# A change to a kernel

A Trainium2 kernel in raw Bass. Each change is traced through the code before it is run; then its result is given, and at the end why.

## The inputs

From the reference program:

~~~python
D_MODEL = 1024
BATCH = 1
SEQ = 256
DEPTH = 2
N_EVEN = (DEPTH + 1) // 2
N_ODD = DEPTH // 2
EPS = 1e-6
ATTN_WIDTH = D_MODEL // 2
CONV_WIDTH = D_MODEL // 2
DA_HEADS = 4
DA_HEAD_DIM = ATTN_WIDTH // (2 * DA_HEADS)
DA_V_DIM = 2 * DA_HEAD_DIM
Q_BLOCK = 128
CONV_KERNEL = 31
CONV_GROUPS = 8
AB_IN_WIDTH = 3 * ATTN_WIDTH + 2 * CONV_WIDTH
HGRN_HEADS = 8
HGRN_KDIM = D_MODEL // HGRN_HEADS
HGRN_VDIM = D_MODEL // HGRN_HEADS
HGRN_CHUNK = 32
HGRN_IN_WIDTH = 4 * D_MODEL
FFN_DENSE = 2816
N_EXPERTS = 8
TOP_K = 2
FFN_EXPERT = 3584
kernel_name = 'hybrid_diffattn_conformer_hgrn2_moe'
_drawn_inputs = setup_inputs
def setup_inputs(seed: int = 0) -> dict:
    key = jax.random.key(seed)
    ks = jax.random.split(key, 22)
    def normal(k, shape, scale):
        return jax.random.normal(k, shape, jnp.float32) * scale
    def gain(k, shape):
        return 1.0 + normal(k, shape, 0.02)
    return {
        'x': normal(ks[0], (BATCH, SEQ, D_MODEL), 1.0),
        'mix_norm': gain(ks[1], (DEPTH, D_MODEL)),
        'ffn_norm': gain(ks[2], (DEPTH, D_MODEL)),
        'ab_w_in': normal(ks[3], (N_EVEN, D_MODEL, AB_IN_WIDTH), D_MODEL ** -0.5),
        'ab_w_out': normal(ks[4], (N_EVEN, ATTN_WIDTH + CONV_WIDTH, D_MODEL), (ATTN_WIDTH + CONV_WIDTH) ** -0.5),
        'da_q_gain': gain(ks[5], (N_EVEN, DA_HEAD_DIM)),
        'da_k_gain': gain(ks[6], (N_EVEN, DA_HEAD_DIM)),
        'da_lambda': normal(ks[7], (N_EVEN, 4, DA_HEAD_DIM), 0.1),
        'da_subln': gain(ks[8], (N_EVEN, DA_V_DIM)),
        'conv_dw': normal(ks[9], (N_EVEN, CONV_KERNEL, CONV_WIDTH), CONV_KERNEL ** -0.5),
        'conv_dw_bias': normal(ks[10], (N_EVEN, CONV_WIDTH), 0.01),
        'conv_gn_gain': gain(ks[11], (N_EVEN, CONV_WIDTH)),
        'conv_gn_bias': normal(ks[12], (N_EVEN, CONV_WIDTH), 0.01),
        'hgrn_w_in': normal(ks[13], (N_ODD, D_MODEL, HGRN_IN_WIDTH), D_MODEL ** -0.5),
        'hgrn_lb_logits': normal(ks[14], (N_ODD, HGRN_HEADS * HGRN_KDIM), 0.5),
        'hgrn_norm': gain(ks[15], (N_ODD, D_MODEL)),
        'hgrn_w_out': normal(ks[16], (N_ODD, D_MODEL, D_MODEL), D_MODEL ** -0.5),
        'ffn_w_in': normal(ks[17], (N_EVEN, D_MODEL, 2 * FFN_DENSE), D_MODEL ** -0.5),
        'ffn_w_out': normal(ks[18], (N_EVEN, FFN_DENSE, D_MODEL), FFN_DENSE ** -0.5),
        'moe_router': normal(ks[19], (N_ODD, D_MODEL, N_EXPERTS), D_MODEL ** -0.5),
        'moe_w_in': normal(ks[20], (N_ODD, N_EXPERTS, D_MODEL, 2 * FFN_EXPERT), D_MODEL ** -0.5),
        'moe_w_out': normal(ks[21], (N_ODD, N_EXPERTS, FFN_EXPERT, D_MODEL), FFN_EXPERT ** -0.5),
    }
def setup_inputs(seed=0):
    import zlib
    import numpy as np
    out = dict(_drawn_inputs(seed))
    spreads = {}
    factors = {'da_k_gain': 9.224,
     'conv_dw_bias': 3.763,
     'conv_gn_gain': 13.393,
     'conv_gn_bias': 26.574,
     'hgrn_norm': 28.762,
     'da_subln': 6.353,
     'ffn_norm': 6.685}
    for name, (base, spread) in spreads.items():
        noise = np.random.default_rng([zlib.crc32(name.encode()), seed]).standard_normal(out[name].shape)
        drawn = base * np.exp(spread * noise) if base else spread * noise
        out[name] = __import__('jax').numpy.asarray(drawn.astype(out[name].dtype))
    for name, factor in factors.items():
        out[name] = (out[name] * factor).astype(out[name].dtype)
    return out
~~~

## The kernel

This version passes the check below. Parts that the changes do not touch are left out, as marked.

~~~python
import math
from contextlib import ExitStack
import concourse.bass as bass
from concourse import mybir
ALU = mybir.AluOpType
ACT = mybir.ActivationFunctionType
AX = mybir.AxisListType
F32 = mybir.dt.float32
F32R = mybir.dt.float32r
BF16 = mybir.dt.bfloat16
I8 = mybir.dt.int8
I32 = mybir.dt.int32
P = 128
T = 256
TT = T // P
D = 1024
KC = D // P
UC = 256
UNIT = KC * UC
OC = UNIT // D
R = 6
S = 3
# ... lines 23 to 26 left out
TAPS = 31
PE_TAPS = 6
HH = 8
NE = 8
CAP = 128
LAM_INIT = 0.8 - 0.6 * math.exp(-0.3 * 0)
NEG = -1.0e30
U_AB_IN, N_AB_IN = 0, 10
U_AB_OUT, N_OUT = 10, 4
U_FFN = 14
FFN_STEPS = 11
# ... lines 38 to 45 stand in the diff
C_MIX, C_FFN, C_HN, C_LB, C_DWB, C_GG, C_GB, C_SUB, C_QG, C_KG = 0, 16, 32, 40, 48, 52, 56, 60, 61, 62
N_PAR = 63
LEVELS = [1, 2, 4, 8, 16, 32, 64]
PAIRS = 4
O_BANK = (7, 6, 0, 1)
GROUPS = PAIRS * (HH // 2) * TT
def build(nc, A, out):
    with ExitStack() as ctx:
        def sb(name, shape, dt=F32):
            return ctx.enter_context(nc.sbuf_tensor(name, shape, dt))
        def sem(name):
            return ctx.enter_context(nc.semaphore(name))
        bank = ctx.enter_context(nc.psum_tensor("bank", [P, 8, 512], F32))
        raw = sb("raw", [P, R, UNIT])
        w_h = sb("w_h", [P, S, UNIT], F32R)
        w_l = sb("w_l", [P, S, UNIT], F32R)
# ... lines 62 to 65 left out
        ident = sb("ident", [P, P])
# ... lines 67 to 69 left out
        before = sb("before", [P, P])
        slot_no = sb("slot_no", [P, 2, P])
# ... lines 72 to 81 left out
        ident_h = sb("ident_h", [P, P], BF16)
# ... lines 83 to 102 left out
        key_t, qry_t, val_n, lf_h, lf_l, att, dq, dk, decay, lb = phase([
            ("key_t", [P, HH, T], F32), ("qry_t", [P, HH, T], F32), ("val_n", [P, TT, D], F32),
            ("lf_h", [P, TT, D], F32R), ("lf_l", [P, TT, D], F32R), ("att", [P, HH, 3, P], F32),
            ("dq", [P, 2, 512], F32), ("dk", [P, 2, 512], F32), ("decay", [P, 2, 512], F32), ("lb", [P, 5, HH], F32)])
        (gain_row, x_g, x_b, logit_t, logit, pick, rank, comb, sel, scat, hs_h, hs_l, m_silu, m_act, ma_h, ma_l,
         y_h, y_l) = phase([
            ("gain_row", [P, D], F32), ("x_g", [P, TT, D], F32), ("x_b", [P, 3, TT, D], BF16), ("logit_t", [NE, T], F32),
# ... lines 110 to 118 stand in the diff
            return key_t[:, 2 * j:2 * j + 2, :].rearrange("p a t -> p (a t)")
        def o_inv(j):
            return qry_t[:, 2 * j:2 * j + 2, :].rearrange("p a t -> p (a t)")
        def o_nrm(j):
            return (dq, dk)[j // 2][:, j % 2, :]
        log_f = att[:, :, 0:2, :].rearrange("p h a t -> p h (a t)")
        w_in = [sem(f"w_in{i}") for i in range(R)]
        w_high, w_used = sem("w_high"), sem("w_used")
        w_low, w_low_pool = sem("w_low"), sem("w_low_pool")
        x_in, par_in, lam_in, rout_in, gain_in = sem("x_in"), sem("par_in"), sem("lam_in"), sem("rout_in"), sem("gain_in")
        par_in_pool = sem("par_in_pool")
        par_t, par_cp = sem("par_t"), sem("par_cp")
        const, dve_const = sem("const"), sem("dve_const")
        n_sq, n_ln, n_rs, n_xn, n_t, n_high, n_low = (sem(f"n_{k}") for k in "sq ln rs xn t high low".split())
        o_part, x_add = sem("o_part"), sem("x_add")
        lam_d, lam_e, sub_g, lb_d = sem("lam_d"), sem("lam_e"), sem("sub_g"), sem("lb_d")
        c_s, c_g, c_y, c_diag, c_pe, c_sum = (sem(k) for k in "c_s c_g c_y c_diag c_pe c_sum".split())
        qk_raw, qk_sq, qk_ms, qk_ln, qk_rs, q_n, v_cp = (sem(k) for k in "qk_raw qk_sq qk_ms qk_ln qk_rs q_n v_cp".split())
        s_sc, s_mx, s_nm, s_ex, s_rc, s_p0, s_w = (sem(k) for k in "s_sc s_mx s_nm s_ex s_rc s_p0 s_w".split())
        a_t, a_wt, a_o, a_sq, a_ms, a_ln, a_rs, a_of, a_h, a_l = (sem(f"a_{k}") for k in "t wt o sq ms ln rs of h l".split())
        g_m, g_c, g_sq, g_v, g_ln, g_rs, g_n, g_s, g_h, g_l = (sem(f"g_{k}") for k in "m c sq v ln rs n s h l".split())
        f_silu, f_mul, f_high, f_low = (sem(f"f_{k}") for k in "silu mul high low".split())
        hg_ev, hg_d, hg_ln, hg_t, hg_h, hg_l, hg_gg, hg_z = (sem(f"hg_{k}") for k in "ev d ln t h l gg z".split())
        hd, hd_cp, sp_d, sp_e, sp_m, sp_k, sp_s, sp_c0, sp_c1 = (sem(k) for k in "hd hd_cp sp_d sp_e sp_m sp_k sp_s sp_c0 sp_c1".split())
        o_o, o_sq, o_ms, o_ln, o_rs, o_n, o_g, o_h, o_l = (sem(f"o_{k}") for k in "o sq ms ln rs n g h l".split())
# ... lines 144 to 150 stand in the diff
            return w.rearrange("(c p) f -> p c f", p=P)
        def out_rows(w):
            return w.rearrange("(s c p) d -> s p c d", p=P, c=OC)
        ab_in, ab_out = in_cols(A["ab_w_in"][0]), out_rows(A["ab_w_out"][0])
# ... lines 155 to 163 stand in the diff
            return g + 1 - len([n for n in range(g + 1) if n >= GROUPS - 8 and n % 2 == 0])
        def wait_split(eng, u0, rounds=0):
            if POOL_FROM <= u0 < POOL_TO:
                eng.wait_ge(w_low_pool, u0 - POOL_FROM + 1)
            elif u0 < POOL_FROM:
                eng.wait_ge(w_low, u0 + 1)
            else:
                eng.wait_ge(w_low, u0 + 1 - (POOL_TO - POOL_FROM) + R * rounds)
        def level_of(t, g, li):
# ... lines 173 to 178 stand in the diff
            if u0 >= R:
                wait_split(sp, u0 - R, rounds)
            sp.dma_start(view(raw, u0 % R), src).then_inc(w_in[u0 % R], 16)
        def split_high(act, u0, rounds=0):
            act.wait_ge(w_in[u0 % R], 16 * (u0 // R + 1) + 16 * rounds)
            if u0 >= S:
                act.wait_ge(w_used, u0 - S + 1 + R * rounds)
            act.activation(w_h[:, u0 % S, :], raw[:, u0 % R, :], ACT.Copy).then_inc(w_high, 1)
        def split_low(eng, u0, rounds=0):
            eng.wait_ge(w_high, u0 + 1 + R * rounds)
            eng.tensor_tensor(w_l[:, u0 % S, :], raw[:, u0 % R, :], w_h[:, u0 % S, :],
                              ALU.subtract).then_inc(w_low_pool if POOL_FROM <= u0 < POOL_TO else w_low, 1)
        block = ctx.enter_context(nc.Block())
        def param_rows(eng, done, *rows):
            for src, at in rows:
                v = src.rearrange("l (c p) -> (l c) p", p=P)
                eng.dma_start(par_rows[at:at + v.shape[0], :], v).then_inc(done, 16)
        @block.gpsimd
        def _(pool):
            made = [0]
            def step(ins):
                made[0] += 1
                ins.then_inc(const, 1)
                pool.wait_ge(const, made[0])
# ... lines 203 to 246 left out
            for n, h in enumerate(LEVELS):
                nb = P // (2 * h)
# ... lines 249 to 297 left out
        def _(sp):
            for tt in range(TT):
                sp.dma_start(x[:, tt, :], A["x"][0, tt * P:(tt + 1) * P, :]).then_inc(x_in, 16)
            sp.wait_ge(const, n_const["rows"])
            with nc.allow_non_contiguous_dma(reason="small parameters, loaded once"):
                sp.dma_start(dw_rows[0:TAPS * 4, :], A["conv_dw"].rearrange("o k (c p) -> (o k c) p", p=P)).then_inc(par_in, 16)
# ... lines 304 to 314 left out
            with sp.Fori(0, 4) as j:
                for k in (0, 1):
                    u0 = U_FFN + 5 + 3 * k
                    ffn_ab(u0, j * 2 + (2 + k), j)
                    load(sp, u0 + 2, as_out, ffn_out[j * 2 + (1 + k)], j)
            ffn_ab(U_FFN + 29, 10)
            load(sp, U_FFN + 31, as_out, ffn_out[9])
            load(sp, U_FFN + 32, as_out, ffn_out[10])
            for i in range(N_HG_IN):
                load(sp, U_HG_IN + i, as_in, hg_in[:, :, HG_ORDER[i]:HG_ORDER[i] + UC])
# ... lines 325 to 365 stand in the diff
            def norm_scale(n):
                dve.wait_ge(n_rs, n + 1)
                for tt in range(TT):
                    dve.tensor_scalar(xn[:, tt, :], x[:, tt, :], n_stat[:, n, 2, tt:tt + 1], None, ALU.mult).then_inc(n_xn, 1)
            def norm_low(n, col):
                for j in range(4):
                    dve.wait_ge(n_high, 8 * n + 2 * j + 2)
                    b = j if n == 3 else 4 + j
                    for c in range(2):
                        dve.scalar_tensor_tensor(out=h_l[:, 2 * j + c, :], in0=bank[:, b, c * T:(c + 1) * T],
                                                 scalar=par[:, col + 2 * j + c:col + 2 * j + c + 1], in1=h_h[:, 2 * j + c, :],
                                                 op0=ALU.mult, op1=ALU.subtract).then_inc(n_low, 1)
            def residual(units):
                for tt in range(TT):
                    if tt == 0:
                        dve.wait_ge(o_part, {U_FFN: 1, U_HG_IN: 2, U_MOE: 3}[units])
                    else:
                        dve.wait_ge(w_used, units)
                    for half in range(2):
                        v = x[:, tt, half * 512:(half + 1) * 512]
                        dve.tensor_tensor(v, bank[:, 4 + 2 * tt + half, :], v, ALU.add).then_inc(x_add, 1)
# ... lines 387 to 406 left out
            def conv_taps(i, first, end):
                if first == 0:
# ... lines 409 to 412 left out
                    first = 1
# ... lines 414 to 629 left out
            done = [0]
            def step(ins):
                done[0] += 1
                ins.then_inc(r_d, 1)
                dve.wait_ge(r_d, done[0])
# ... lines 635 to 638 left out
            dve.tensor_copy(logit_t[:], bank[0:NE, 4, 0:T]).then_inc(r_lc, 1)
            dve.wait_ge(r_lg, 1)
            step(dve.tensor_copy(logit[:, 0, :, :], bank[:, 5, 0:TT * NE].rearrange("p (a e) -> p a e", a=TT)))
            for k in range(2):
                src, sl = logit[:, 2 * k + 0, :, :] if k == 0 else logit[:, 3, :, :], logit[:, 4 + k, :, :]
# ... lines 644 to 652 left out
            step(dve.tensor_tensor(logit[:, 6, :, :], logit[:, 4, :, :], logit[:, 5, :, :], ALU.add))
            n_const["sel"] = done[0]
            dve.wait_ge(r_e, 1)
            step(dve.tensor_scalar(pick[:, 6, :], pick[:, 5, :], 1.0, None, ALU.add))
            step(dve.reciprocal(pick[:, 7, :], pick[:, 6, :]))
            step(dve.tensor_tensor(pick[:, 8, :], pick[:, 5, :], pick[:, 7, :], ALU.mult))
            step(dve.tensor_tensor(logit[:, 7, :, :], logit[:, 4, :, :], wide(pick[:, 7, :]), ALU.mult))
# ... lines 660 to 744 stand in the diff
                moe_round(1)
        @block.scalar
        def _(act):
            act.wait_ge(const, n_const["rows"])
# ... lines 749 to 915 left out
            for i in range(N_HG_IN - 1):
                act.wait_ge(w_used, U_HG_IN + i + 1)
                src = bank[:, (U_HG_IN + i) % 2, :].rearrange("p (a t) -> p a t", a=2)
# ... lines 919 to 952 left out
            act.wait_ge(w_used, U_HG_OUT)
            for j in range(4):
                if j == 3:
                    act.activation(gate_t[:, HH - 2:HH, :], bank[:, 2, :].rearrange("p (a t) -> p a t", a=2), ACT.Silu).then_inc(hg_ev, 1)
                    split_high(act, U_HG_OUT + 2)
                act.wait_ge(o_g, j + 1)
                act.activation(h_h[:, 2 * j:2 * j + 2, :], o_nrm(j).rearrange("p (a t) -> p a t", a=2), ACT.Copy).then_inc(o_h, 1)
            for u in range(U_HG_OUT, U_MOE - 1):
                split_high(act, u + 3)
            norm_sums(3)
            split_high(act, U_MOE + 2)
            norm_high(3, C_FFN + 8)
            for part in range(2):
                for tt in range(TT):
                    act.wait_ge(x_gain, 2 * part + tt + 1)
# ... lines 968 to 1023 stand in the diff
            with act.If(over > 0):
                moe_round(1)
        @block.tensor
        def _(pe):
            def three(o, a_high, a_low, b_high, b_low, start, stop):
                pe.matmul(o, a_high, b_high, start=start, stop=False, skip_group_check=True)
                pe.matmul(o, a_high, b_low, start=False, stop=False, skip_group_check=True)
                return pe.matmul(o, a_low, b_high, start=False, stop=stop, skip_group_check=True)
# ... lines 1032 to 1035 left out
            def unit_to_features(u0, b, rounds=0, norm=None):
                wait_split(pe, u0, rounds)
                wh, wl = as_in(w_h, u0 % S), as_in(w_l, u0 % S)
                for mch in range(2):
                    f = slice(mch * P, (mch + 1) * P)
                    for c in range(KC):
                        if norm is not None and mch == 0:
                            pe.wait_ge(n_low, KC * norm + c + 1)
                        last = three(bank[:, b, mch * T:(mch + 1) * T], wh[:, c, f], wl[:, c, f], h_h[:, c, :], h_l[:, c, :],
                                     c == 0, c == KC - 1)
                last.then_inc(w_used, 1)
            def unit_to_tokens(u0, b, midway=None):
                wait_split(pe, u0)
                wh, wl = as_in(w_h, u0 % S), as_in(w_l, u0 % S)
# ... lines 1050 to 1057 left out
            def unit_out(u0, ah, al, first, last_unit, rounds=0, midway=None):
                wait_split(pe, u0, rounds)
                wh, wl = as_out(w_h, u0 % S), as_out(w_l, u0 % S)
# ... lines 1061 to 1106 left out
            for b in range(6):
# ... lines 1108 to 1111 left out
                for g in range(n):
# ... lines 1113 to 1115 left out
                    last = pe.matmul(bank[:, 2 + b, g * w + qt * P:g * w + (qt + 1) * P], ident_b[:], mask_b[:], start=False, stop=True,
                                     skip_group_check=True)
# ... lines 1118 to 1122 left out
            for c in range(2):
                for k in range(PE_TAPS):
                    first = TAPS - PE_TAPS + k
# ... lines 1126 to 1134 left out
            for b in range(2):
                for h in (2 * b, 2 * b + 1):
                    pe.wait_ge(a_wt, h + 1)
                    o = (h % 2) * T
                    pe.matmul(bank[:, 6 + b, o:o + T], v_n[:, 0, h * P:(h + 1) * P], w_t[:, h, 0:T], start=True, stop=False,
                              skip_group_check=True)
# ... lines 1141 to 1168 left out
            def ffn_body(s0, j, b):
                nb = 1 - b
# ... lines 1171 to 1236 left out
            def head_outputs(j):
# ... lines 1238 to 1241 left out
                for h in (2 * j, 2 * j + 1):
                    o = (h % 2) * T
                    pe.matmul(bank[:, O_BANK[j], o:o + T], val_n[:, 0, h * P:(h + 1) * P], att[:, h, 0:2, :], start=True, stop=False,
                              skip_group_check=True)
# ... lines 1246 to 1277 left out
            for c in range(KC):
                pe.wait_ge(n_low, KC * 3 + c + 1)
                three(bank[0:NE, 4, 0:T], router_h[:, c, :], router_l[:, c, :], h_h[:, c, :], h_l[:, c, :], c == 0, False)
                last = pe.matmul(bank[0:NE, 4, 0:T], router_l[:, c, :], h_l[:, c, :], start=False, stop=c == KC - 1,
                                 skip_group_check=True)
            last.then_inc(r_lt, 1)
            pe.wait_ge(r_lc, 1)
            for tt in range(TT):
                last = pe.transpose(bank[:, 5, tt * NE:(tt + 1) * NE], logit_t[:, tt * P:(tt + 1) * P], ident[0:NE, 0:NE])
            last.then_inc(r_lg, 1)
            pe.wait_ge(r_d, n_const["sel"])
            s0, s1 = logit[:, 6, 0, :], logit[:, 6, 1, :]
            pe.matmul(bank[:, 4, 0:NE], before[:], s0, start=True, stop=True)
            pe.matmul(bank[:, 4, NE:2 * NE], ones[:], s0, start=True, stop=False)
# ... lines 1292 to 1381 stand in the diff
            over = pe.value_load(flag[0:1, 0:1], min_val=0, max_val=1)
            with pe.If(over > 0):
                moe_round(1)
_INS = ['x', 'mix_norm', 'ffn_norm', 'ab_w_in', 'ab_w_out', 'da_q_gain', 'da_k_gain', 'da_lambda', 'da_subln',
# ... lines 1386 to 1400 left out
~~~

## The check

Each version is built for the chip and then run in the instruction-level simulator with its race detector on. The run must end, and the outputs must be finite and agree with the reference within bounds. A version can fail by a data race, a semaphore race, a deadlock, NaN or inf, wrong values, a read of memory that it has not written, or a refusal by the build. The simulator fills memory that was never written with NaN and refuses most reads of bytes that still belong to an earlier tile.

## Change 1, to the kernel above

~~~diff
--- before.py
+++ after.py
@@ -38,8 +38,11 @@
 U_HG_IN, N_HG_IN = U_FFN + 3 * FFN_STEPS, 16
 U_HG_OUT = U_HG_IN + N_HG_IN
 U_MOE = U_HG_OUT + N_OUT
-MOE_STEPS = 14
-MOE_UNITS = 3 * MOE_STEPS
+MC = 512
+KH = KC // 2
+MOE_STEPS = 7
+STEP_UNITS = 6
+MOE_UNITS = NE * MOE_STEPS * STEP_UNITS
 AB_ORDER = [1536, 2048, 1792, 2304, 0, 256, 512, 768, 1024, 1280]
 HG_ORDER = [1024 + 256 * i for i in range(4)] + [256 * i for i in range(4)] \
     + [3072 + 256 * i for i in range(3)] + [2048 + 256 * i for i in range(4)] + [3072 + 256 * 3]
@@ -110,9 +113,9 @@
             ("logit", [P, 12, 2, NE], F32), ("pick", [P, 12, 2], F32),
             ("rank", [P, TT * (NE + 1)], F32),
             ("comb", [P, TT * (NE + 1)], F32),
-            ("sel", [P, 2, P], BF16), ("scat", [P, T], F32R),
-            ("hs_h", [P, KC, P], F32R), ("hs_l", [P, KC, P], F32R), ("m_silu", [P, UC], F32), ("m_act", [P, UC], F32),
-            ("ma_h", [P, 2, UC], F32R), ("ma_l", [P, 2, UC], F32R), ("y_h", [P, D], F32R), ("y_l", [P, D], F32R)])
+            ("sel", [P, 2, TT, P], BF16), ("scat", [P, T], F32R),
+            ("hs_h", [P, 2, KC, P], F32R), ("hs_l", [P, 2, KC, P], F32R), ("m_silu", [P, MC], F32), ("m_act", [P, MC], F32),
+            ("ma_h", [P, 2, MC], F32R), ("ma_l", [P, 2, MC], F32R), ("y_h", [P, D], F32R), ("y_l", [P, D], F32R)])
         diag = w_t[:].rearrange("p h (a t) -> p (h a) t", t=P)
         gate_t = xn[:].rearrange("p a (b t) -> p (a b) t", t=T)
         def o_sqs(j):
@@ -144,7 +147,7 @@
         r_high, r_low, r_lt, r_lc, r_lg, r_d, r_e, r_rank, r_flag = (sem(f"r_{k}") for k in "high low lt lc lg d e rank flag".split())
         x_gain, x_part = sem("x_gain"), sem("x_part")
         m_sel, m_gat, m_pt, m_scat, m_hh, m_hl = (sem(f"m_{k}") for k in "sel gat pt scat hh hl".split())
-        m_si, m_mul, m_t, m_ah, m_al, m_yh, m_yl, m_sc, m_add = (sem(f"m_{k}") for k in "si mul t ah al yh yl sc add".split())
+        m_si, m_mul, m_t, m_ah, m_al, m_yh, m_yl, m_sc, m_add, m_o = (sem(f"m_{k}") for k in "si mul t ah al yh yl sc add o".split())
         stored = sem("stored")
         n_const = {}
         def in_cols(w):
@@ -155,9 +158,11 @@
         ffn_in, ffn_out = in_cols(A["ffn_w_in"][0]), out_rows(A["ffn_w_out"][0])
         hg_in, hg_out = in_cols(A["hgrn_w_in"][0]), out_rows(A["hgrn_w_out"][0])
         FFN_UP = FFN_STEPS * UC
-        MOE_UP = MOE_STEPS * UC
+        MOE_UP = MOE_STEPS * MC
         def as_in(t, slot):
             return t[:, slot, :].rearrange("p (c f) -> p c f", c=KC)
+        def as_half(t, slot):
+            return t[:, slot, :].rearrange("p (c f) -> p c f", c=KH)
         def as_out(t, slot):
             return t[:, slot, :].rearrange("p (c d) -> p c d", c=OC)
         def second(g):
@@ -173,6 +178,18 @@
             return t[:, g % 2, :].rearrange("p (a l t) -> p a l t", a=2, l=2)[:, :, li, :]
         def half_of(v, h, half):
             return v.rearrange("p a (b s r) -> p a b s r", s=2, r=h)[:, :, :, half, :]
+        def moe_experts(r, body, fori):
+            u, n0 = U_MOE + r * MOE_UNITS + 4, r * NE
+            s0 = n0 * MOE_STEPS
+            def expert(e, at, rounds, parity, last):
+                for j in range(MOE_STEPS):
+                    body(e=e, n=e + n0, j=j, s=e * MOE_STEPS + (s0 + j), u0=u + (at * MOE_STEPS + j) * STEP_UNITS, rounds=rounds,
+                         hb=parity, b=(parity + j) % 2, first=at == 0, last=last)
+            expert(0, 0, 0, 0, False)
+            with fori(0, (NE - 2) // 2) as pair:
+                for h in range(2):
+                    expert(pair * 2 + (1 + h), 1 + h, pair * (2 * MOE_STEPS), 1 - h, False)
+            expert(NE - 1, NE - 1, 0, 1, True)
         def last_scores(g):
             return g if g // 8 == 3 and g % 2 == 0 and g >= 26 else g - 1
         def load(sp, u0, view, src, rounds=0):
@@ -325,41 +342,33 @@
             for i in range(N_OUT):
                 load(sp, U_HG_OUT + i, as_out, hg_out[i])
             w1, w2 = A["moe_w_in"][0], A["moe_w_out"][0]
-            def moe_a(u0, e, step, rounds):
-                load(sp, u0, as_in, in_cols(w1[e])[:, :, bass.ds(step * UC, UC)], rounds)
-            def moe_b(u0, e, step, rounds):
-                load(sp, u0, as_in, in_cols(w1[e])[:, :, bass.ds(step * UC + MOE_UP, UC)], rounds)
-            def moe_c(u0, e, step, rounds):
-                load(sp, u0, as_out, out_rows(w2[e])[step], rounds)
-            def expert(u, e, nxt, rounds):
-                moe_b(u + 3, e, 1, rounds)
-                moe_c(u + 4, e, 0, rounds)
-                with sp.Fori(0, 6) as j:
-                    for k in (0, 1):
-                        moe_a(u + 5 + 3 * k, e, j * 2 + (2 + k), rounds + j)
-                        moe_b(u + 6 + 3 * k, e, j * 2 + (2 + k), rounds + j)
-                        moe_c(u + 7 + 3 * k, e, j * 2 + (1 + k), rounds + j)
-                moe_c(u + 41, e, 13, rounds)
-                moe_a(u + 42, nxt, 0, rounds)
-                moe_b(u + 43, nxt, 0, rounds)
-                moe_a(u + 44, nxt, 1, rounds)
+            def moe_pair(u0, e, step, rounds):
+                for up in range(2):
+                    for half in range(2):
+                        src = in_cols(w1[e])[:, half * KH:(half + 1) * KH, up * MOE_UP + step * MC:up * MOE_UP + (step + 1) * MC]
+                        load(sp, u0 + 2 * up + half, as_half, src, rounds)
+            def moe_rows(u0, e, step, rounds):
+                for half in range(2):
+                    load(sp, u0 + half, as_out, out_rows(w2[e])[2 * step + half], rounds)
+            def moe_body(e, n, j, s, u0, rounds, hb, b, first, last):
+                end = last and j == MOE_STEPS - 1
+                if not end:
+                    moe_pair(u0, e if j < MOE_STEPS - 1 else e + 1, (j + 1) % MOE_STEPS, rounds)
+                moe_rows(u0 if end else u0 + 4, e, j, rounds)
             def moe_round(r):
-                u = U_MOE + r * NE * MOE_UNITS
-                with sp.Fori(0, NE - 1) as e:
-                    expert(u, e, e + 1, e * 7)
-                expert(u, NE - 1, 0, 7 * (NE - 1))
-            moe_a(U_MOE, 0, 0, 0)
-            moe_b(U_MOE + 1, 0, 0, 0)
-            moe_a(U_MOE + 2, 0, 1, 0)
+                moe_pair(U_MOE + r * MOE_UNITS, 0, 0, 0)
+                moe_experts(r, moe_body, sp.Fori)
             moe_round(0)
             sp.wait_ge(r_flag, 1)
             over = sp.value_load(flag[0:1, 0:1], min_val=0, max_val=1)
             with sp.If(over > 0):
                 moe_round(1)
-            for tt in range(TT):
-                sp.wait_ge(m_add, over * (4 * (NE + 1)) + (4 * NE + 3 + 2 * tt))
-                sp.dma_start(out[0, tt * P:(tt + 1) * P, :], x[:, tt, :]).then_inc(stored, 16)
-            sp.wait_ge(stored, 16 * TT)
+            for half in range(2):
+                for tt in range(TT):
+                    v = slice(half * 512, (half + 1) * 512)
+                    sp.wait_ge(m_add, over * (4 * NE) + (4 * NE - 3 + 2 * half + tt))
+                    sp.dma_start(out[0, tt * P:(tt + 1) * P, v], x[:, tt, v]).then_inc(stored, 16)
+            sp.wait_ge(stored, 16 * 4)
         @block.vector
         def _(dve):
             dve.memset(eps[:], EPS).then_inc(dve_const, 1)
@@ -660,85 +669,95 @@
             step(dve.tensor_tensor(logit[:, 8, :, :], logit[:, 5, :, :], wide(pick[:, 8, :]), ALU.mult))
             step(dve.memset(comb[:], 0.0))
             step(dve.memset(rank[:], -1.0))
-            step(dve.tensor_tensor(comb[:].rearrange("p (a e) -> p a e", a=TT)[:, :, 1:], logit[:, 7, :, :], logit[:, 8, :, :], ALU.add))
+            step(dve.tensor_tensor(comb[:].rearrange("p (a e) -> p a e", a=TT)[:, :, 0:NE], logit[:, 7, :, :], logit[:, 8, :, :], ALU.add))
             dve.wait_ge(r_rank, 1)
             step(dve.scalar_tensor_tensor(out=logit[:, 9, :, :], in0=bank[:, 4, 0:TT * NE].rearrange("p (a e) -> p a e", a=TT), scalar=1.0,
                                           in1=logit[:, 6, :, :], op0=ALU.add, op1=ALU.mult))
             step(dve.tensor_scalar(rank[:].rearrange("p (a e) -> p a e", a=TT)[:, :, 0:NE], logit[:, 9, :, :], -1.0, None, ALU.add))
-            dve.memset(pick[:, 11, :], 0.0).then_inc(m_add, 1)
-            def choose(e, r, n):
+            def choose(e, r, b):
                 for tt in range(TT):
-                    dve.tensor_scalar(sel[:, tt, :], slot_no[:, r, :], rank[:, bass.ds(e + tt * (NE + 1), 1)], None,
+                    dve.tensor_scalar(sel[:, b, tt, :], slot_no[:, r, :], rank[:, bass.ds(e + tt * (NE + 1), 1)], None,
                                       ALU.is_equal).then_inc(m_sel, 1)
-            def residual_part(e, tt, n):
+            def residual_part(e, n, tt, half, bk, done):
+                dve.wait_ge(m_sc, n * 4 + done)
+                v = x[:, tt, half * 512:(half + 1) * 512]
+                dve.scalar_tensor_tensor(out=v, in0=bank[:, bk, :], scalar=comb[:, bass.ds(e + tt * (NE + 1), 1)], in1=v,
+                                         op0=ALU.mult, op1=ALU.add).then_inc(m_add, 1)
+            def residual_tile(e, n, tt):
                 for half in range(2):
-                    dve.wait_ge(m_sc, n * 4 + (2 * tt + half + 1))
-                    v = x[:, tt, half * 512:(half + 1) * 512]
-                    dve.scalar_tensor_tensor(out=v, in0=bank[:, 5 + half, :], scalar=comb[:, bass.ds(e + tt * (NE + 1), 1)], in1=v,
-                                             op0=ALU.mult, op1=ALU.add).then_inc(m_add, 1)
-            def gather_low(n):
-                for j in range(2):
-                    dve.wait_ge(m_hh, n * 2 + (j + 1))
-                    dve.tensor_tensor(hs_l[:, 4 * j:4 * j + 4, :], bank[:, 5 + j, :].rearrange("p (c t) -> p c t", c=4),
-                                      hs_h[:, 4 * j:4 * j + 4, :], ALU.subtract).then_inc(m_hl, 1)
-            def moe_mul(g, b):
-                dve.wait_ge(m_si, g + 1)
-                dve.tensor_tensor(m_act[:], m_silu[:], bank[:, b, UC:2 * UC], ALU.mult).then_inc(m_mul, 1)
-            def moe_low(g, b):
-                dve.wait_ge(m_ah, g + 1)
-                dve.tensor_tensor(ma_l[:, b, :], bank[:, 2, 0:UC], ma_h[:, b, :], ALU.subtract).then_inc(m_al, 1)
-            def moe_step(u, k, gs, rounds, last=False):
-                moe_mul(gs, (1 + k) % 2)
-                split_low(dve, u + 6 + 3 * k, rounds)
-                split_low(dve, u + 7 + 3 * k, rounds)
-                moe_low(gs, (1 + k) % 2)
-                if last:
-                    moe_mul(gs + 1, k % 2)
-                split_low(dve, u + 8 + 3 * k, rounds)
+                    residual_part(e, n, tt, half, 5 + half, 2 * tt + half + 1)
+            def gather_low(n, b):
+                for i in range(2):
+                    dve.wait_ge(m_hh, n * 2 + (i + 1))
+                    dve.tensor_tensor(hs_l[:, b, 4 * i:4 * i + 4, :], bank[:, 5 + i, :].rearrange("p (c t) -> p c t", c=4),
+                                      hs_h[:, b, 4 * i:4 * i + 4, :], ALU.subtract).then_inc(m_hl, 1)
+            def moe_mul(s):
+                dve.wait_ge(m_si, s + 1)
+                dve.tensor_tensor(m_act[:], m_silu[:], bank[:, 1, :], ALU.mult).then_inc(m_mul, 1)
+            def moe_low(s, b):
+                dve.wait_ge(m_ah, s + 1)
+                dve.tensor_tensor(ma_l[:, b, :], bank[:, 2, :], ma_h[:, b, :], ALU.subtract).then_inc(m_al, 1)
+            def out_low(n, i):
+                dve.wait_ge(m_yh, n * 2 + (i + 1))
+                dve.tensor_tensor(y_l[:, i * 512:(i + 1) * 512], bank[:, 3 + i, :],
+                                  y_h[:, i * 512:(i + 1) * 512], ALU.subtract).then_inc(m_yl, 1)
+            def mul_after(s, u0, rounds):
+                dve.wait_ge(w_used, u0 + 1 + R * rounds)
+                if not (isinstance(s, int) and s == 0):
+                    dve.wait_ge(m_t, s)
+                moe_mul(s)
+            def moe_body(e, n, j, s, u0, rounds, hb, b, first, last):
+                final, end = last and j == MOE_STEPS - 2, last and j == MOE_STEPS - 1
+                if end:
+                    return
+                if j == 0 and not first:
+                    for i in range(2):
+                        out_low(n - 1, i)
+                if j == 4 and not last:
+                    gather_low(n + 1, 1 - hb)
+                split_low(dve, u0 + 3, rounds)
+                moe_low(s, b)
+                if j in (1, 2) and not first:
+                    residual_tile(e - 1, n - 1, j - 1)
+                split_low(dve, u0 + 4, rounds)
+                if j == 3 and not last:
+                    if not first:
+                        dve.wait_ge(m_pt, n)
+                    choose(e + 1, turn[0], 1 - hb)
+                split_low(dve, u0 + 5, rounds)
+                mul_after(s + 1, u0 + 3, rounds)
+                split_low(dve, u0 + 6, rounds)
+                if final:
+                    moe_low(s + 1, 1 - b)
+                split_low(dve, u0 + 7, rounds)
+                if not final:
+                    split_low(dve, u0 + 8, rounds)
+            turn = [0]
             def moe_round(r):
-                u = U_MOE + r * NE * MOE_UNITS
-                g0 = r * NE * MOE_STEPS
-                n0 = r * (NE + 1)
+                turn[0] = r
+                u = U_MOE + r * MOE_UNITS
+                n0, s0 = r * NE, r * NE * MOE_STEPS
                 if r:
                     dve.wait_ge(m_pt, n0)
-                choose(0, r, n0)
+                choose(0, r, 0)
                 if r == 0:
                     step(dve.tensor_reduce(pick[:, 9, 0:1], bank[:, 4, TT * NE:(TT + 1) * NE], AX.X, ALU.max))
                     step(dve.tensor_scalar(pick[:, 10, 0:1], pick[:, 9, 0:1], CAP + 0.5, None, ALU.is_gt))
                     dve.tensor_copy(flag[:], pick[:, 10, 0:1]).then_inc(r_flag, 1)
-                dve.memset(scat[:].bitcast(F32), 0.0).then_inc(m_scat, 1)
-                dve.memset(y_h[:].bitcast(F32), 0.0).then_inc(m_yl, 1)
-                dve.memset(y_l[:].bitcast(F32), 0.0).then_inc(m_yl, 1)
-                gather_low(n0)
-                with dve.Fori(0, NE) as e:
-                    q = e * 7
-                    g = e * MOE_STEPS + g0
-                    n = e + n0
-                    split_low(dve, u + 3, q)
-                    moe_mul(g, 0)
-                    residual_part(e, 0, n)
-                    split_low(dve, u + 4, q)
-                    moe_low(g, 0)
-                    split_low(dve, u + 5, q)
-                    residual_part(e, 1, n)
-                    dve.wait_ge(m_pt, e + (n0 + 1))
-                    choose(e + 1, r, n + 1)
-                    with dve.Fori(0, 5) as j:
-                        for k in (0, 1):
-                            moe_step(u, k, g + j * 2 + (1 + k), q + j)
-                    for k in (0, 1):
-                        moe_step(u + 5 * 6, k, g + (11 + k), q, k == 1)
-                    gather_low(n + 1)
-                    moe_low(g + 13, 1)
-                    split_low(dve, u + 42, q)
-                    split_low(dve, u + 43, q)
-                    for j in range(2):
-                        dve.wait_ge(m_yh, e * 2 + (r * NE * 2 + j + 1))
-                        dve.tensor_tensor(y_l[:, j * 512:(j + 1) * 512], bank[:, 3 + j, :],
-                                          y_h[:, j * 512:(j + 1) * 512], ALU.subtract).then_inc(m_yl, 1)
-                    split_low(dve, u + 44, q)
-                for tt in range(TT):
-                    residual_part(NE, tt, NE + n0)
+                else:
+                    for i in range(3):
+                        split_low(dve, u + i)
+                gather_low(n0, 0)
+                for i in (3, 4, 5):
+                    split_low(dve, u + i)
+                mul_after(s0, u + 3, 0)
+                split_low(dve, u + 6)
+                moe_experts(r, moe_body, dve.Fori)
+                for i in range(2):
+                    out_low(n0 + NE - 1, i)
+                for i in range(2):
+                    for tt in range(TT):
+                        residual_part(NE - 1, n0 + NE - 1, tt, i, (5 + tt, tt)[i], 2 * i + tt + 1)
             moe_round(0)
             over = dve.value_load(flag[0:1, 0:1], min_val=0, max_val=1)
             with dve.If(over > 0):
@@ -968,56 +987,62 @@
                     act.activation(x_b[:, part, tt, :], x_g[:, tt, :], ACT.Copy).then_inc(x_part, 1)
             act.wait_ge(r_d, n_const["exp"])
             act.activation(pick[:, 5, :], pick[:, 4, :], ACT.Exp).then_inc(r_e, 1)
-            def gather_high(n):
-                for j in range(2):
-                    act.wait_ge(m_gat, n * 2 + (j + 1))
-                    act.activation(hs_h[:, 4 * j:4 * j + 4, :], bank[:, 5 + j, :].rearrange("p (c t) -> p c t", c=4), ACT.Copy).then_inc(m_hh, 1)
-            def moe_gate(g, first, b_par, b_used):
-                act.wait_ge(w_used, b_used)
-                if not first:
-                    act.wait_ge(m_mul, g)
-                act.activation(m_silu[:], bank[:, b_par, 0:UC], ACT.Silu).then_inc(m_si, 1)
-            def moe_high(g, b):
-                act.wait_ge(m_t, g + 1)
-                act.activation(ma_h[:, b, :], bank[:, 2, 0:UC], ACT.Copy).then_inc(m_ah, 1)
-            def moe_step(u, k, gs, used, rounds):
-                moe_gate(gs, False, (1 + k) % 2, used)
-                split_high(act, u + 6 + 3 * k, rounds)
-                split_high(act, u + 7 + 3 * k, rounds)
-                moe_high(gs, (1 + k) % 2)
-                split_high(act, u + 8 + 3 * k, rounds)
+            def gather_high(n, b):
+                for i in range(2):
+                    act.wait_ge(m_gat, n * 2 + (i + 1))
+                    act.activation(hs_h[:, b, 4 * i:4 * i + 4, :], bank[:, 5 + i, :].rearrange("p (c t) -> p c t", c=4), ACT.Copy).then_inc(m_hh, 1)
+            def moe_gate(s, u0, rounds):
+                act.wait_ge(w_used, u0 + 1 + R * rounds)
+                if not (isinstance(s, int) and s == 0):
+                    act.wait_ge(m_mul, s)
+                act.activation(m_silu[:], bank[:, 0, :], ACT.Silu).then_inc(m_si, 1)
+            def moe_high(s, b):
+                act.wait_ge(m_t, s + 1)
+                act.activation(ma_h[:, b, :], bank[:, 2, :], ACT.Copy).then_inc(m_ah, 1)
+            def out_high(n, i):
+                act.wait_ge(m_o, n * 2 + (i + 1))
+                act.activation(y_h[:, i * 512:(i + 1) * 512], bank[:, 3 + i, :], ACT.Copy).then_inc(m_yh, 1)
+            def moe_body(e, n, j, s, u0, rounds, hb, b, first, last):
+                final, end = last and j == MOE_STEPS - 2, last and j == MOE_STEPS - 1
+                if end:
+                    return
+                if j == 0 and not first:
+                    for i in range(2):
+                        out_high(n - 1, i)
+                if j == 4:
+                    if not last:
+                        gather_high(n + 1, 1 - hb)
+                    act.wait_ge(m_pt, n + 1)
+                    if not first:
+                        act.wait_ge(m_sc, n * 4)
+                    act.activation(scat[:], bank[:, 7, 0:T], ACT.Copy).then_inc(m_scat, 1)
+                split_high(act, u0 + 3, rounds)
+                moe_high(s, b)
+                split_high(act, u0 + 4, rounds)
+                moe_gate(s + 1, u0 + 1, rounds)
+                split_high(act, u0 + 5, rounds)
+                split_high(act, u0 + 6, rounds)
+                if final:
+                    moe_high(s + 1, 1 - b)
+                split_high(act, u0 + 7, rounds)
+                if not final:
+                    split_high(act, u0 + 8, rounds)
             def moe_round(r):
-                u = U_MOE + r * NE * MOE_UNITS
-                g0 = r * NE * MOE_STEPS
-                n0 = r * (NE + 1)
+                u = U_MOE + r * MOE_UNITS
+                n0, s0 = r * NE, r * NE * MOE_STEPS
                 act.activation(m_silu[:, 0:1], eps[:], ACT.Silu)
-                gather_high(n0)
-                with act.Fori(0, NE) as e:
-                    q = e * 7
-                    g = e * MOE_STEPS + g0
-                    split_high(act, u + 3, q)
-                    act.wait_ge(w_used, e * MOE_UNITS + (u + 2))
-                    act.activation(m_silu[:], bank[:, 0, 0:UC], ACT.Silu).then_inc(m_si, 1)
-                    split_high(act, u + 4, q)
-                    moe_high(g, 0)
-                    split_high(act, u + 5, q)
-                    with act.Fori(0, 5) as j:
-                        for k in (0, 1):
-                            moe_step(u, k, g + j * 2 + (1 + k), e * MOE_UNITS + j * 6 + (u + 4 + 3 * k), q + j)
-                    act.wait_ge(m_pt, e + (n0 + 1))
-                    act.wait_ge(m_sc, e * 4 + (4 * n0 + 4))
-                    act.activation(scat[:], bank[:, 7, 0:T], ACT.Copy).then_inc(m_scat, 1)
-                    for k in (0, 1):
-                        moe_step(u + 5 * 6, k, g + (11 + k), e * MOE_UNITS + (u + 34 + 3 * k), q)
-                    moe_gate(g + 13, False, 1, e * MOE_UNITS + (u + 40))
-                    gather_high(e + (n0 + 1))
-                    moe_high(g + 13, 1)
-                    split_high(act, u + 42, q)
-                    split_high(act, u + 43, q)
-                    act.wait_ge(w_used, e * MOE_UNITS + (u + 42))
-                    for j in range(2):
-                        act.activation(y_h[:, j * 512:(j + 1) * 512], bank[:, 3 + j, :], ACT.Copy).then_inc(m_yh, 1)
-                    split_high(act, u + 44, q)
+                if r:
+                    for i in range(3):
+                        split_high(act, u + i)
+                gather_high(n0, 0)
+                split_high(act, u + 3)
+                split_high(act, u + 4)
+                moe_gate(s0, u + 1, 0)
+                split_high(act, u + 5)
+                split_high(act, u + 6)
+                moe_experts(r, moe_body, act.Fori)
+                for i in range(2):
+                    out_high(n0 + NE - 1, i)
             moe_round(0)
             act.wait_ge(r_flag, 1)
             over = act.value_load(flag[0:1, 0:1], min_val=0, max_val=1)
@@ -1292,90 +1317,107 @@
             pe.matmul(bank[:, 4, NE:2 * NE], before[:], s1, start=False, stop=True)
             pe.matmul(bank[:, 4, 2 * NE:3 * NE], ones[:], s0, start=True, stop=False)
             pe.matmul(bank[:, 4, 2 * NE:3 * NE], ones[:], s1, start=False, stop=True).then_inc(r_rank, 1)
-            def gather(n):
+            def gather(n, b):
                 pe.wait_ge(m_sel, n * 2 + 2)
-                pe.wait_ge(m_add, n * 4 + 1)
-                for j in range(2):
+                for i in range(2):
                     for c in range(4):
-                        f = slice((4 * j + c) * P, (4 * j + c + 1) * P)
+                        f = slice((4 * i + c) * P, (4 * i + c + 1) * P)
                         for tt in range(TT):
                             for part in range(3):
-                                last = pe.matmul(bank[:, 5 + j, c * P:(c + 1) * P], x_b[:, part, tt, f], sel[:, tt, :],
+                                last = pe.matmul(bank[:, 5 + i, c * P:(c + 1) * P], x_b[:, part, tt, f], sel[:, b, tt, :],
                                                  start=tt == 0 and part == 0, stop=tt == 1 and part == 2, skip_group_check=True)
                     last.then_inc(m_gat, 1)
-                pe.wait_ge(m_scat, n + 1)
+            def turn_selection(b):
                 for tt in range(TT):
-                    last = pe.matmul(bank[:, 7, tt * P:(tt + 1) * P], sel[:, tt, :], ident_h[:], start=True, stop=True)
+                    last = pe.matmul(bank[:, 7, tt * P:(tt + 1) * P], sel[:, b, tt, :], ident_h[:], start=True, stop=True)
                 last.then_inc(m_pt, 1)
-            def scatter(tt, n):
-                if tt == 0:
-                    pe.wait_ge(m_yl, n * 2 + 2)
-                    pe.wait_ge(m_scat, n + 1)
-                else:
-                    pe.wait_ge(m_add, n * 4 + 3)
+            def scatter(tt, half, bk):
+                v = slice(half * 512, (half + 1) * 512)
+                pe.matmul(bank[:, bk, :], scat[:, tt * P:(tt + 1) * P], y_h[:, v], start=True, stop=False, skip_group_check=True)
+                pe.matmul(bank[:, bk, :], scat[:, tt * P:(tt + 1) * P], y_l[:, v], start=False, stop=True,
+                          skip_group_check=True).then_inc(m_sc, 1)
+            def moe_in(u0, b, half, hb, rounds):
+                wait_split(pe, u0, rounds)
+                wh, wl = as_half(w_h, u0 % S), as_half(w_l, u0 % S)
+                for c in range(KH):
+                    k = half * KH + c
+                    last = three(bank[:, b, :], hs_h[:, hb, k, :], hs_l[:, hb, k, :], wh[:, c, :], wl[:, c, :], k == 0, k == KC - 1)
+                last.then_inc(w_used, 1)
+            def moe_turn(s):
+                pe.wait_ge(m_mul, s + 1)
+                for c in range(4):
+                    last = pe.transpose(bank[:, 2, c * P:(c + 1) * P], m_act[:, c * P:(c + 1) * P], ident[:])
+                last.then_inc(m_t, 1)
+            def moe_out(u0, j, half_unit, b, rounds):
+                wait_split(pe, u0, rounds)
+                wh, wl = as_out(w_h, u0 % S), as_out(w_l, u0 % S)
+                first, last_unit = j == 0 and half_unit == 0, j == MOE_STEPS - 1 and half_unit == 1
                 for half in range(2):
                     v = slice(half * 512, (half + 1) * 512)
-                    pe.matmul(bank[:, 5 + half, :], scat[:, tt * P:(tt + 1) * P], y_h[:, v], start=True, stop=False, skip_group_check=True)
-                    pe.matmul(bank[:, 5 + half, :], scat[:, tt * P:(tt + 1) * P], y_l[:, v], start=False, stop=True,
-                              skip_group_check=True).then_inc(m_sc, 1)
-            def moe_in(u0, b, half, rounds):
-                wait_split(pe, u0, rounds)
-                wh, wl = as_in(w_h, u0 % S), as_in(w_l, u0 % S)
-                for c in range(KC):
-                    last = three(bank[:, b, half * UC:(half + 1) * UC], hs_h[:, c, :], hs_l[:, c, :], wh[:, c, :], wl[:, c, :],
-                                 c == 0, c == KC - 1)
-                last.then_inc(w_used, 1)
-            def moe_turn(g):
-                pe.wait_ge(m_mul, g + 1)
-                for c in range(2):
-                    last = pe.transpose(bank[:, 2, c * P:(c + 1) * P], m_act[:, c * P:(c + 1) * P], ident[:])
-                last.then_inc(m_t, 1)
-            def moe_out(u0, g, b, first, last_unit, rounds, turn=None):
-                pe.wait_ge(m_al, g + 1)
-                wait_split(pe, u0, rounds)
-                wh, wl = as_out(w_h, u0 % S), as_out(w_l, u0 % S)
-                for c in range(OC):
-                    if c == 1 and turn is not None:
-                        moe_turn(turn)
-                    t = slice(c * P, (c + 1) * P)
-                    for half in range(2):
-                        v = slice(half * 512, (half + 1) * 512)
+                    for c in range(OC):
+                        t = slice((half_unit * OC + c) * P, (half_unit * OC + c + 1) * P)
                         last = three(bank[:, 3 + half, :], ma_h[:, b, t], ma_l[:, b, t], wh[:, c, v], wl[:, c, v],
                                      first and c == 0, last_unit and c == OC - 1)
+                    if last_unit and half == 0:
+                        last.then_inc(m_o, 1)
                 last.then_inc(w_used, 1)
-            def moe_step(u, k, gs, rounds, last=False):
-                pe.wait_ge(m_mul, gs)
-                moe_in(u + 5 + 3 * k, k, 0, rounds)
-                moe_turn(gs)
-                moe_in(u + 6 + 3 * k, k, 1, rounds)
-                moe_out(u + 7 + 3 * k, gs, (1 + k) % 2, False, False, rounds, gs + 1 if last else None)
+                if last_unit:
+                    pe.sem_inc(m_o, 1)
+            def moe_body(e, n, j, s, u0, rounds, hb, b, first, last):
+                final, end = last and j == MOE_STEPS - 2, last and j == MOE_STEPS - 1
+                if not end:
+                    if j == 4:
+                        if not last:
+                            if not first:
+                                pe.wait_ge(m_add, n * 4)
+                            gather(n + 1, 1 - hb)
+                        if not first:
+                            pe.wait_ge(m_scat, n)
+                        turn_selection(hb)
+                    nb = hb
+                    if j == MOE_STEPS - 1:
+                        nb = 1 - hb
+                        pe.wait_ge(m_hl, n * 2 + 4)
+                    pe.wait_ge(m_si, s + 1)
+                    moe_in(u0, 0, 0, nb, rounds)
+                    moe_turn(s)
+                    moe_in(u0 + 1, 0, 1, nb, rounds)
+                    moe_in(u0 + 2, 1, 0, nb, rounds)
+                    moe_in(u0 + 3, 1, 1, nb, rounds)
+                pe.wait_ge(m_al, s + 1)
+                if j == 0 and not first:
+                    pe.wait_ge(m_yl, n * 2)
+                uo = u0 if end else u0 + 4
+                moe_out(uo, j, 0, b, rounds)
+                if final:
+                    moe_turn(s + 1)
+                moe_out(uo + 1, j, 1, b, rounds)
+                if j in (0, 1) and not first:
+                    if j == 0:
+                        pe.wait_ge(m_scat, n)
+                    else:
+                        pe.wait_ge(m_add, n * 4 - 2)
+                    for half in range(2):
+                        scatter(j, half, 5 + half)
             def moe_round(r):
-                u = U_MOE + r * NE * MOE_UNITS
-                g0 = r * NE * MOE_STEPS
-                n0 = r * (NE + 1)
-                gather(n0)
-                with pe.Fori(0, NE) as e:
-                    q = e * 7
-                    g = e * MOE_STEPS + g0
-                    n = e + n0
-                    pe.wait_ge(m_hl, e * 2 + (2 * n0 + 2))
-                    moe_in(u, 0, 0, q)
-                    moe_in(u + 1, 0, 1, q)
-                    scatter(0, n)
-                    moe_in(u + 2, 1, 0, q)
-                    moe_turn(g)
-                    moe_in(u + 3, 1, 1, q)
-                    scatter(1, n)
-                    moe_out(u + 4, g, 0, True, False, q)
-                    with pe.Fori(0, 5) as j:
-                        for k in (0, 1):
-                            moe_step(u, k, g + j * 2 + (1 + k), q + j)
-                    gather(n + 1)
-                    for k in (0, 1):
-                        moe_step(u + 5 * 6, k, g + (11 + k), q, k == 1)
-                    moe_out(u + 41, g + 13, 1, False, True, q)
-                for tt in range(TT):
-                    scatter(tt, NE + n0)
+                u = U_MOE + r * MOE_UNITS
+                n0, s0 = r * NE, r * NE * MOE_STEPS
+                if r:
+                    pe.wait_ge(m_add, 4 * n0)
+                gather(n0, 0)
+                pe.wait_ge(m_hl, n0 * 2 + 2)
+                for half in range(2):
+                    moe_in(u + half, 0, half, 0, 0)
+                if r:
+                    pe.wait_ge(m_mul, s0)
+                for half in range(2):
+                    moe_in(u + 2 + half, 1, half, 0, 0)
+                moe_experts(r, moe_body, pe.Fori)
+                pe.wait_ge(m_scat, n0 + NE)
+                for half in range(2):
+                    pe.wait_ge(m_yl, (n0 + NE - 1) * 2 + half + 1)
+                    for tt in range(TT):
+                        scatter(tt, half, (5 + tt, tt)[half])
             pe.wait_ge(x_gain, 6)
             moe_round(0)
             pe.wait_ge(r_flag, 1)
~~~

### Trace

1. Hunks in order.
 - Constants: `MC = 512`, `KH = 4`, 7 steps of 6 units, `MOE_UNITS` = 336.
 - Tiles: `sel`, `hs_h`, `hs_l` doubled; `m_silu`, `m_act`, `ma_h`, `ma_l` widened to 512.
 - Semaphores: `m_o` is new.
 - Helpers: `MOE_UP` = 3584, `as_half`, and `moe_experts` (expert 0, three trips over two experts, expert 7).
 - SP: new weight loads, and output stored in four halves.
 - DVE: `comb` columns 0 to 7, no initial memsets, new body, last residual through banks 5, 6, 0, 1.
 - ACT: new body and `out_high`.
 - PE: gate in bank 0, up in bank 1, transposes in 2, result in 3 and 4, gather/scatter in 5 and 6, selection in 7, plus `pe.sem_inc(m_o, 1)`.

2. Space. The printed list of the MoE phase sums to 26608 bytes before `sel`. Adding 1024 + 1024 + 8192 + 8192 + 2048 + 2048 + 4096 + 4096 + 4096 + 4096 gives 65520. The HGRN phase is 5 × 8192 + 12288 + 3 × 4096 + 160 = 65696. By these sums, without padding, the new phase stays 176 bytes below its neighbour. `phase` itself is left out; if it overlays the lists, nothing grows.

3. Do the new offsets overlay live data? If tiles are laid in list order, `m_silu` falls in `att`, and `y_h` mostly in `dk`. ACT writes `m_silu` only after the last norm and `r_d`, which follow the reads of those tiles. Closed.

4. Unit numbering. `U_MOE` = 14 + 33 + 16 + 4 = 67. Expert 0 prefetches units 67 to 70, and its first body has u0 = 71. 4 + 55 × 6 + 2 = 336, equal to `MOE_UNITS`. One pair trip advances 84 units, and `R * rounds` = 6 × 14 × pair agrees. 84 is a multiple of 6 and of 3, so static slots hold. Expert 7 has `at` = 7, rounds 0, first u0 = 71 + 294.

5. Weights. `moe_pair` loads gate halves at u0, u0+1 and up halves at u0+2, u0+3; PE reads them in that order through `as_half`, [P, 4, 512] = 2048 elements. Rows use `[2 * step + half]`, 0 to 13, matching `t` chunks 0 to 3 of `ma_h`. The last step loads rows at u0 and u0+1, which are `uo` and `uo + 1`.

6. First trip. ACT splits 70 and 71, gates after `w_used` ≥ 69, then splits 72 and 73. DVE splits 70 to 72, multiplies after `w_used` ≥ 71, then splits 73. PE waits `m_si` ≥ 1 before overwriting bank 0, and `m_mul` ≥ 1 in `moe_turn(0)` before bank 1. ACT then splits 74 at `w_used` ≥ 72. Does `split_high(u0 + 8)` deadlock? It needs `w_used` ≥ u0+6, hence PE's row units, which need `m_al` ≥ s+1 and lows u0+4, u0+5; DVE does those earlier. Closed.

7. Middle trip, expert 3 (n = 3, parity 1). DVE chooses expert 4 into `sel[0]` at j = 3 after `m_pt` ≥ 3, past expert 2's turn. At j = 4 PE waits `m_add` ≥ 12, gathers on `m_sel` ≥ 10, waits `m_scat` ≥ 3 and turns `sel[1]`. ACT copies `scat` after `m_pt` ≥ 4 and `m_sc` ≥ 12. At j = 6 PE waits `m_hl` ≥ 10, two per expert for 0 to 4. Seven steps per expert continue the alternation of `b`. These close.

8. Scatter of the previous expert. At j = 0 PE waits `m_yl` ≥ 6 before restarting banks 3 and 4, then `m_scat` ≥ 3. At j = 1 it waits `m_add` ≥ 10, the first residual tile. `y_h` is rewritten only after ACT's earlier `m_sc` wait. Closed.

9. Expert 7 skips `pe.wait_ge(m_add, n * 4)`. Can the final scatter overwrite bank 5 or 6 under the residual of expert 6? It waits `m_yl` ≥ 15, raised by an `out_low` that follows those residuals on DVE, whose queue is strict FIFO. Banks 0 and 1 were released by `m_mul` in the final `moe_turn`. Closed.

10. Output counts. Experts 0 to 6 give `m_add` 28, and the last gives 29 to 32 in order half, then tile. SP waits for 29, 30, 31, 32, plus 32 when `over` is 1. Equal. `comb` columns 0:NE match index e. Removing the memsets exposes nothing: `scat`, `y_h` and `y_l` are fully written before their first scatter.

11. The result handoff. In the last unit, bank 3's last matmul does `then_inc(m_o, 1)`, bank 4's last matmul does `last.then_inc(w_used, 1)`, and then comes `pe.sem_inc(m_o, 1)`. ACT reads bank 4 after `act.wait_ge(m_o, n * 2 + (i + 1))` with i = 1. What does that second increment prove? The Trainium skill's PSUM page says that a sequencer semaphore operation waits only for dispatch of earlier engine instructions, and that the increment must sit on the producing instruction or on a drain. It is therefore not a completion signal for bank 4.

12. Does another wait cover the read? For experts 0 to 6, ACT's j = 6 body ends with `split_high(act, u0 + 8, rounds)`, which waits `w_used` ≥ u0+6. That count includes unit u0+5, the last result unit, so both banks are complete. Step 11's suspicion closes there.

13. Expert 7 differs. ACT's last split is `split_high(act, u0 + 7, rounds)` at j = 5, waiting `w_used` ≥ u0+5. The result units are u0+6 and u0+7, and the j = 6 body returns at once. Then `out_high(n0 + NE - 1, i)` waits only `m_o` ≥ 15 and 16. Six 512-column matmuls into bank 4 precede the bare increment in the stream, and TensorE's queue is 64 deep. The 16th count can arrive while they run, so ACT may read bank 4 while PE writes it. The early count can even stand in for bank 3's completion, since both feed `m_o`.

14. Round 1: PE waits `m_add` ≥ 32 before gathering and DVE waits `m_pt` ≥ 8. `moe_gate(56)` waits `m_mul` ≥ 56. No further gap.

15. Weighing. Unit counts, banks 0 to 2, gather, scatter and the stores close. The one open access is ACT's final read of bank 4 for expert 7, met in round 0 on every input. It is ordered only if `sem_inc` on the PE queue waits for the matmuls, which the printed lines do not show and the Trainium skill's rule for sequencer operations denies. The forecast is a data race on bank 4. A semaphore race on `m_o` is a second reading, and a pass remains possible if the builder makes the increment wait for completion.

Verdict before the run: it fails with a data race (chance of passing: 45 in 100).

### Result

The version failed with a semaphore race.

~~~text
SemaphoreRace: Activation (I-6804) waits for semaphore $229 m_o >= 15, which can be met by PE (I-13572) (incremented it to 15) and also by PE (I-13579) (incremented it to 16): on hardware the wait may pass after either.
~~~

## Trying a fix

Step 13 found it: I-13572, bank 3's last matmul, supplies count 15, while I-13579, the bare `pe.sem_inc(m_o, 1)`, supplies 16 unordered after it. The repair can drop that increment and order bank 4 by `w_used`, which its last matmul raises.

~~~diff
--- before.py
+++ after.py
@@ -1001,5 +1001,6 @@
                 act.activation(ma_h[:, b, :], bank[:, 2, :], ACT.Copy).then_inc(m_ah, 1)
             def out_high(n, i):
-                act.wait_ge(m_o, n * 2 + (i + 1))
+                if i == 0:
+                    act.wait_ge(m_o, n + 1)
                 act.activation(y_h[:, i * 512:(i + 1) * 512], bank[:, 3 + i, :], ACT.Copy).then_inc(m_yh, 1)
             def moe_body(e, n, j, s, u0, rounds, hb, b, first, last):
@@ -1043,4 +1044,6 @@
                 moe_experts(r, moe_body, act.Fori)
                 for i in range(2):
+                    if i == 1:
+                        act.wait_ge(w_used, u + MOE_UNITS)
                     out_high(n0 + NE - 1, i)
             moe_round(0)
@@ -1362,6 +1365,4 @@
                         last.then_inc(m_o, 1)
                 last.then_inc(w_used, 1)
-                if last_unit:
-                    pe.sem_inc(m_o, 1)
             def moe_body(e, n, j, s, u0, rounds, hb, b, first, last):
                 final, end = last and j == MOE_STEPS - 2, last and j == MOE_STEPS - 1
~~~

`m_o` now rises once per expert, on bank 3's last matmul, so `n + 1` matches. Experts 0 to 6 already hold both banks through `split_high(u0 + 8)`. For expert 7, `u + MOE_UNITS` is 403 in round 0, exactly the count after its last unit. No space changes and no deadlock is visible, because unit 402 waits for nothing from `out_high`. A hidden fault in the final scatter remains the main risk, so a pass is likely. Chance of passing: 84 in 100.

The patched version passed the check.

The passing run confirms that the message is gone and that no second fault appears in what it executed; the patched version was not run on a chip. The patch cures the fault and keeps the early copy of bank 3 for expert 7. No run shows whether round 1 executed.

"unit 402 waits for nothing from `out_high`" is true only of expert 7's calls: expert 6's calls lead to PE's `m_yl` wait at j = 0.

## Why change 1 failed

The rule that decides the case is the one step 11 takes from the Trainium skill's PSUM page: a bare sequencer increment follows dispatch, not completion. Where no earlier wait already covers the counted increments, a wait is unsafe when an increment that it did not count can meet it as well and is ordered neither after the wait nor after the increments that it counted.

Before the change, ACT waited for `w_used` at `e * MOE_UNITS + (u + 42)`, raised by the last matmul of the last result unit, before copying either bank.

By that page a chip could be harmed: ACT may read bank 3 or 4 while PE still writes it, a collision or stale data (not run).

The trace in hindsight. Steps 11 to 13 reached the faulty increment and the unprotected expert. Step 13 also wrote that the early count "can even stand in for bank 3's completion, since both feed `m_o`", which is the message itself.

Step 15 went wrong. It called ACT's read of bank 4 "the one open access" and made the semaphore race only "a second reading". It expected the fault to show first as a memory race.

ACT runs `out_high` with i = 0 before i = 1, so expert 7's wait for bank 3 comes before its read of bank 4. Bank 3 was open as well.

The estimate of 45 also left room for a builder that makes the increment wait for completion, against the rule that step 11 had cited.

To carry over. When a change raises one semaphore both from an engine instruction and from a bare `sem_inc` on the same queue, check every wait on either count, for instance in a peeled last pass where another wait has dropped out. With no drain or covering wait on that queue before it, the bare increment follows dispatch, so it can supply a count meant for the engine instruction, and its own count does not show that the work before it is complete.
